# A change to a kernel

A Trainium2 kernel in Tile for eight cores. Each change is traced through the code before it is run; then its result is given, and at the end why.

## The inputs

From the reference program:

~~~python
D_MODEL = 1024
BATCH = 1
SEQ = 1024
DEPTH = 1
CONV_CH = D_MODEL // 2
CONV_WIDTH = 31
DA_HEADS = 4
DA_HEAD_DIM = 64
DA_V_DIM = 2 * DA_HEAD_DIM
ATTN_W = DA_HEADS * DA_V_DIM
N_BRANCH = 2
COL_CONV = 2 * CONV_CH
COL_Q = DA_HEADS * 2 * DA_HEAD_DIM
COL_K = DA_HEADS * 2 * DA_HEAD_DIM
COL_V = ATTN_W
COL_GATE = N_BRANCH * D_MODEL
IN_COLS = COL_CONV + COL_Q + COL_K + COL_V + COL_GATE
N_GROUPS = 4
EXPERTS_PER_GROUP = 8
N_EXPERTS = N_GROUPS * EXPERTS_PER_GROUP
TOP_K_IN_GROUP = 2
D_EXPERT = D_MODEL // 2
Q_BLOCK = 128
ROW_BLOCK = 128
EPS = 1e-6
kernel_name = "hybrid_conv_diffattn_hmoe_block"
_drawn_inputs = setup_float32
def setup_float32(seed: int = 0) -> dict:
    key = jax.random.key(0)
    ks = jax.random.split(key, 26)
    f32 = jnp.float32
    def nrm(k, shape, scale):
        return jax.random.normal(k, shape, f32) * scale
    L, D, C = DEPTH, D_MODEL, CONV_CH
    return {
        "x": nrm(ks[0], (BATCH, SEQ, D), 1.0),
        "attn_norm_g": 1.0 + nrm(ks[1], (L, D), 0.05),
        "w_in": nrm(ks[2], (L, D, IN_COLS), D ** -0.5),
        "conv_dw_w": nrm(ks[3], (L, CONV_WIDTH, C), CONV_WIDTH ** -0.5),
        "conv_dw_b": nrm(ks[4], (L, C), 0.02),
        "conv_ln_g": 1.0 + nrm(ks[5], (L, C), 0.05),
        "conv_ln_b": nrm(ks[6], (L, C), 0.02),
        "w_conv_out": nrm(ks[7], (L, C, D), C ** -0.5),
        "q_norm_g": 1.0 + nrm(ks[8], (L, DA_HEAD_DIM), 0.05),
        "k_norm_g": 1.0 + nrm(ks[9], (L, DA_HEAD_DIM), 0.05),
        "lambda_q1": nrm(ks[10], (L, DA_HEAD_DIM), 0.1),
        "lambda_k1": nrm(ks[11], (L, DA_HEAD_DIM), 0.1),
        "lambda_q2": nrm(ks[12], (L, DA_HEAD_DIM), 0.1),
        "lambda_k2": nrm(ks[13], (L, DA_HEAD_DIM), 0.1),
        "subln_g": 1.0 + nrm(ks[14], (L, DA_V_DIM), 0.05),
        "w_attn_out": nrm(ks[15], (L, ATTN_W, D), ATTN_W ** -0.5),
        "w_out": nrm(ks[16], (L, D, D), D ** -0.5),
        "ffn_norm_g": 1.0 + nrm(ks[17], (L, D), 0.05),
        "w_router_group": nrm(ks[18], (L, D, N_GROUPS), D ** -0.5),
        "b_router_group": nrm(ks[19], (L, N_GROUPS), 0.01),
        "w_router_expert": nrm(ks[20], (L, D, N_EXPERTS), D ** -0.5),
        "b_router_expert": nrm(ks[21], (L, N_EXPERTS), 0.01),
        "w_gate_e": nrm(ks[22], (L, N_EXPERTS, D, D_EXPERT), D ** -0.5),
        "w_up_e": nrm(ks[23], (L, N_EXPERTS, D, D_EXPERT), D ** -0.5),
        "w_down_e": nrm(ks[24], (L, N_EXPERTS, D_EXPERT, D), D_EXPERT ** -0.5),
    }
def setup_float32(seed=0):
    import zlib
    import numpy as np
    out = dict(_drawn_inputs(seed))
    spreads = {}
    factors = {'conv_ln_b': 3.378, 'lambda_q1': 4.68, 'b_router_group': 5.086, 'b_router_expert': 4.785}
    for name, (base, spread) in spreads.items():
        noise = np.random.default_rng([zlib.crc32(name.encode()), seed]).standard_normal(out[name].shape)
        drawn = base * np.exp(spread * noise) if base else spread * noise
        out[name] = __import__('jax').numpy.asarray(drawn.astype(out[name].dtype))
    for name, factor in factors.items():
        out[name] = (out[name] * factor).astype(out[name].dtype)
    return out
def setup_inputs():
    return {k: jnp.asarray(v).astype(jnp.bfloat16) for k, v in setup_float32(0).items()}
~~~

## The kernel

This version passes the check below.

~~~python
import concourse.bass as bass
from concourse import mybir
from concourse.kernels.custom_comms.mesh import (
    tile_mesh_allgather_device,
    tile_mesh_alltoall_device,
    tile_mesh_einops_device,
)
from concourse.masks import make_identity
BF = mybir.dt.bfloat16
F32 = mybir.dt.float32
I32 = mybir.dt.int32
U32 = mybir.dt.uint32
A = mybir.ActivationFunctionType
OP = mybir.AluOpType
AX = mybir.AxisListType
G8 = [list(range(8))]
EPS = 1e-6
NB = 8
def input_shard_spec():
    e = ("core_a", "core_b", "hbm")
    return {
        "w_gate_e": (None, e, None, None),
        "w_up_e": (None, e, None, None),
        "w_down_e": (None, e, None, None),
        "conv_dw_w": (None, None, e),
        "conv_dw_b": (None, e),
    }
def kernel(tc, ins, outs):
    nc = tc.nc
    pid = nc.sync.partition_id()
    V, S, PE, PL = nc.vector, nc.scalar, nc.tensor, nc.gpsimd
    with (
        tc.sbuf_pool(name="const", bufs=1) as cp,
        tc.sbuf_pool(name="big", bufs=1) as bp,
        tc.sbuf_pool(name="wts", bufs=1) as wp,
        tc.sbuf_pool(name="work", bufs=2) as wk,
        tc.psum_pool(name="ps", bufs=1) as pp,
        tc.tile_pool(name="dram", bufs=1, space=bass.MemoryType.DRAM) as dp,
    ):
        def bank(shape, tag, bufs, dt=F32):
            return pp.tile(shape, dt, name="ps_" + tag, tag=tag, bufs=bufs)
        w_in = ins["w_in"][0]
        xin = ins["x"][0]
        x = bp.tile([128, NB, 1024], BF, name="x", offset=0)
        wall = bp.tile([128, 8, 384], BF, name="wall", offset=32768)
        wgt = bp.tile([128, 8, 256], BF, name="wgt", offset=38912)
        def wcol(off, n):
            return w_in[:, bass.ds(off, n)].rearrange("(k p) f -> p k f", p=128)
        def ldx(b):
            nc.sync.dma_start(out=x[:, b, :], in_=xin[b * 128:(b + 1) * 128, :])
        rows = cp.tile([32, 128], BF, name="rows")
        V.memset(rows[:], 0.0)
        S.dma_start(out=rows[0:8, :], in_=ins["attn_norm_g"][0].rearrange("(k p) -> k p", p=128))
        ldx(0)
        ldx(1)
        nc.sync.dma_start(out=wall[:, :, 0:64], in_=wcol(1024 + pid * 64, 64))
        nc.sync.dma_start(out=wall[:, :, 64:128], in_=wcol(1536 + pid * 64, 64))
        nc.sync.dma_start(out=wall[:, :, 192:320], in_=wcol(2048 + (pid // 2) * 128, 128))
        nc.sync.dma_start(out=wall[:, :, 128:192], in_=wcol(pid * 64, 64))
        nc.sync.dma_start(out=wall[:, :, 320:384], in_=wcol(512 + pid * 64, 64))
        for b in range(2, 8):
            ldx(b)
        bc = cp.tile([128, 6, 64], BF, name="bc")
        for i, n in enumerate(["q_norm_g", "k_norm_g"]):
            S.dma_start(out=bc[:, i, :], in_=ins[n][0].partition_broadcast(128))
        cw = cp.tile([32, 128], BF, name="cw")
        V.memset(cw[:], 0.0)
        S.dma_start(out=cw[0:31, 0:64], in_=ins["conv_dw_w"][0])
        S.dma_start(out=cw[1:31, 64:128], in_=ins["conv_dw_w"][0, 0:30, :])
        dwb = cp.tile([1, 64], BF, name="dwb")
        S.dma_start(out=dwb[:], in_=ins["conv_dw_b"][:, :])
        PL.dma_start(out=rows[8:16, :], in_=ins["ffn_norm_g"][0].rearrange("(k p) -> k p", p=128))
        PL.dma_start(out=rows[16:20, :], in_=ins["conv_ln_g"][0].rearrange("(k p) -> k p", p=128))
        PL.dma_start(out=rows[20:24, :], in_=ins["conv_ln_b"][0].rearrange("(k p) -> k p", p=128))
        PL.dma_start(out=rows[24:25, :], in_=ins["subln_g"][:, :])
        for i, n in enumerate(["lambda_q1", "lambda_k1", "lambda_q2", "lambda_k2"]):
            PL.dma_start(out=bc[:, 2 + i, :], in_=ins[n][0].partition_broadcast(128))
        br = cp.tile([128, 36], BF, name="br")
        PL.dma_start(out=br[:, 0:4], in_=ins["b_router_group"][0].partition_broadcast(128))
        PL.dma_start(out=br[:, 4:36], in_=ins["b_router_expert"][0].partition_broadcast(128))
        nc.sync.dma_start(out=wgt[:], in_=wcol(2560 + pid * 256, 256))
        xo = wp.tile([128, 1024], BF, name="xo")
        nc.sync.dma_start(out=xo[:], in_=xin[bass.ds(pid * 128, 128), :])
        wco = bp.tile([128, 4, 1024], BF, name="wco", offset=98304)
        nc.sync.dma_start(out=wco[:], in_=ins["w_conv_out"][0].rearrange("(k p) f -> p k f", p=128))
        wao = bp.tile([128, 4, 1024], BF, name="wao", offset=106496)
        nc.sync.dma_start(out=wao[:], in_=ins["w_attn_out"][0].rearrange("(k p) f -> p k f", p=128))
        wout = bp.tile([128, 8, 1024], BF, name="wout", offset=114688)
        nc.sync.dma_start(out=wout[:], in_=ins["w_out"][0].rearrange("(k p) f -> p k f", p=128))
        wr = wp.tile([128, 8, 36], BF, name="wr")
        nc.sync.dma_start(out=wr[:, :, 0:4], in_=ins["w_router_group"][0].rearrange("(k p) f -> p k f", p=128))
        nc.sync.dma_start(out=wr[:, :, 4:36], in_=ins["w_router_expert"][0].rearrange("(k p) f -> p k f", p=128))
        GO = {0: (48, 56, 64), 1: (72, 80, 88), 2: (40, 32, 24), 3: (0, 8, 16)}
        weg, weu, wed = [], [], []
        ident = cp.tile([128, 128], BF, name="ident")
        make_identity(nc, ident[:])
        ones = cp.tile([128, 128], BF, name="ones")
        V.memset(ones[:], 1.0)
        tri = cp.tile([128, 128], BF, name="tri")
        PL.affine_select(out=tri[:], in_=ones[:], pattern=[[1, 128]], compare_op=OP.is_ge,
                         fill=0.0, base=0, channel_multiplier=-1)
        stri = cp.tile([128, 128], BF, name="stri")
        PL.affine_select(out=stri[:], in_=ones[:], pattern=[[1, 128]], compare_op=OP.is_ge,
                         fill=0.0, base=-1, channel_multiplier=-1)
        negh = cp.tile([128, 16], F32, name="negh")
        V.memset(negh[:], -0.5)
        iota1 = cp.tile([128, 128], F32, name="iota1")
        PL.iota(iota1[:], [[1, 128]], base=1, channel_multiplier=0, allow_small_or_imprecise_dtypes=True)
        iota1b = cp.tile([128, 128], BF, name="iota1b")
        V.tensor_copy(iota1b[:], iota1[:])
        pcol = cp.tile([128, 1], F32, name="pcol")
        PL.iota(pcol[:], [[0, 1]], base=0, channel_multiplier=1, allow_small_or_imprecise_dtypes=True)
        def rsq(out, ssq, n, scale):
            t = wk.tile([128, n], F32, name="rsq_t", tag=f"rsq{n}")
            PL.tensor_scalar(out=t[:], in0=ssq, scalar1=scale, scalar2=EPS, op0=OP.mult, op1=OP.add)
            PL.tensor_tensor(out=out, in0=t[:], in1=negh[:, 0:n], op=OP.pow)
        gat = cp.tile([128, 8], F32, name="gat")
        pt = bank([128, 8], "t", 2, BF)
        PE.transpose(pt[:], rows[0:8, :], ident[0:8, 0:8])
        V.tensor_copy(gat[:], pt[:])
        def fold(w, c0, c1):
            for k in range(8):
                V.tensor_scalar_mul(w[:, k, c0:c1], w[:, k, c0:c1], gat[:, k:k + 1])
        fold(wall, 0, 384)
        def late_consts():
            pt = bank([128, 32], "t", 2, BF)
            PE.transpose(pt[:], rows[:], ident[0:32, 0:32])
            V.tensor_copy(gcol[:], pt[:])
            V.tensor_scalar_mul(gcolh[:], gcol[:], 0.5)
            V.tensor_scalar_mul(subg[:], gcol[:, 24:25], 0.8)
            V.tensor_tensor(out=lp[:], in0=bc[:, 2:6:2, :], in1=bc[:, 3:6:2, :], op=OP.mult)
            V.tensor_reduce(out=ls[:], in_=lp[:], axis=AX.X, op=OP.add)
            S.activation(le[:], ls[:], A.Exp)
            V.tensor_tensor(out=nlam[:], in0=le[:, 1:2], in1=le[:, 0:1], op=OP.subtract)
            V.tensor_scalar_add(nlam[:], nlam[:], -0.2)
            fold(wgt, 0, 256)
        gcol = cp.tile([128, 32], F32, name="gcol")
        gcolh = cp.tile([128, 32], F32, name="gcolh")
        subg = cp.tile([128, 1], F32, name="subg")
        cwt = cp.tile([128, 32], F32, name="cwt")
        wd = cp.tile([128, 16, 64], BF, name="wd")
        id2 = cp.tile([128, 64], BF, name="id2")
        def conv_consts():
            pt2 = bank([128, 32], "t", 2, BF)
            PE.transpose(pt2[:], cw[:], ident[0:32, 0:32])
            V.tensor_copy(cwt[:], pt2[:])
            V.tensor_copy(id2[0:64, :], ident[0:64, 0:64])
            V.tensor_copy(id2[64:128, :], ident[64:128, 64:128])
            for i in range(16):
                j = 30 - 2 * i
                V.tensor_scalar(out=wd[:, i, :], in0=id2[:], scalar1=cwt[:, j:j + 1], scalar2=0.5,
                                op0=OP.mult, op1=OP.mult)
        gqk = cp.tile([128, 64], F32, name="gqk")
        V.scalar_tensor_tensor(out=gqk[:], in0=bc[:, 0, :], scalar=0.125, in1=bc[:, 1, :], op0=OP.mult, op1=OP.mult)
        gmax = cp.tile([128, 1], F32, name="gmax")
        V.tensor_reduce(out=gmax[:], in_=gqk[:], axis=AX.X, op=OP.max, apply_absolute_value=True)
        nbound = cp.tile([128, 1], F32, name="nbound")
        V.tensor_scalar_mul(nbound[:], gmax[:], -64.0)
        lp = cp.tile([128, 2, 64], F32, name="lp")
        ls = cp.tile([128, 2], F32, name="ls")
        le = cp.tile([128, 2], F32, name="le")
        nlam = cp.tile([128, 1], F32, name="nlam")
        hT = bp.tile([128, 8, 1024], BF, name="hT", offset=16384)
        qkT = wp.tile([64, NB, 2, 128], BF, name="qkT", tag="tqk")
        va = wp.tile([128, NB, 193], BF, name="va")
        V.memset(va[:, :, 192:193], 1.0)
        y2 = wp.tile([128, 33 + 1024], BF, name="y2")
        V.memset(y2[:, 0:33], 0.0)
        osend = bp.tile([128, NB, 128], F32, name="osend", offset=0)
        csend = wp.tile([128, NB, 64], BF, name="csend")
        gsend = bp.tile([128, NB, 256], BF, name="gsend", offset=43008)
        ssx = cp.tile([128, 8], F32, name="ssx")
        msx = cp.tile([128, 8], F32, name="msx")
        ems = cp.tile([128, 8], F32, name="ems")
        rx = cp.tile([128, 8], F32, name="rx")
        rxh = cp.tile([128, 8], F32, name="rxh")
        ssq = cp.tile([128, 16], F32, name="ssq")
        rqk = cp.tile([128, 16], F32, name="rqk")
        cps = bank([128, NB, 64], "c", 1)
        pj = {}
        prs = {}
        ths = {}
        def st_t(b):
            p = bank([128, 8, 128], "t", 2, BF)
            for k in range(8):
                PE.transpose(p[:, k, :], x[:, b, k * 128:(k + 1) * 128], ident[:])
            V.tensor_copy(hT[:, :, b * 128:(b + 1) * 128], p[:])
            junk = wk.tile([128, 1024], BF, name="junk", tag="ba")
            c = slice(b, b + 1)
            S.activation(junk[:], x[:, b, :], A.Square, accum_out=ssx[:, c])
            PL.tensor_scalar(out=msx[:, c], in0=ssx[:, c], scalar1=1.0 / 1024, scalar2=EPS, op0=OP.mult, op1=OP.add)
            PL.tensor_tensor(out=rx[:, c], in0=msx[:, c], in1=negh[:, 0:1], op=OP.pow)
            PL.tensor_scalar(out=rxh[:, c], in0=rx[:, c], scalar1=0.5, scalar2=None, op0=OP.mult)
            PL.tensor_scalar(out=ems[:, c], in0=msx[:, c], scalar1=EPS, scalar2=None, op0=OP.mult)
        def st_p(b):
            p = bank([128, 384], "m", 2)
            pj[b] = p
            for k in range(8):
                PE.matmul(p[:], hT[:, k, b * 128:(b + 1) * 128], wall[:, k, :], start=(k == 0), stop=(k == 7))
            sq = wk.tile([128, 128], BF, name="sq")
            for i in range(2):
                S.activation(sq[:, i * 64:(i + 1) * 64], p[:, i * 64:(i + 1) * 64], A.Square,
                             accum_out=ssq[:, 2 * b + i:2 * b + i + 1])
            c = slice(2 * b, 2 * b + 2)
            t = wk.tile([128, 2], F32, name="tqk")
            PL.tensor_scalar(out=t[:], in0=ssq[:, c], scalar1=1.0 / 64, scalar2=ems[:, b:b + 1], op0=OP.mult, op1=OP.add)
            PL.tensor_tensor(out=rqk[:, c], in0=t[:], in1=negh[:, 0:2], op=OP.pow)
            th = wk.tile([128, 64], BF, name="th")
            S.activation(th[:], p[:, 320:384], A.Tanh, scale=rxh[:, b:b + 1])
            S.mul(va[:, b, 0:192], p[:, 128:320], rx[:, b:b + 1])
            ths[b] = th
        def st_c(b):
            p = pj.pop(b)
            th = ths.pop(b)
            yy = wk.tile([128, 2, 64], BF, name="yy")
            V.scalar_tensor_tensor(out=yy[:], in0=th[:].unsqueeze(1).to_broadcast([128, 2, 64]), scalar=1.0,
                                   in1=va[:, b, 0:64].unsqueeze(1).to_broadcast([128, 2, 64]), op0=OP.add, op1=OP.mult)
            qk = wk.tile([128, 2, 64], BF, name="qk")
            V.scalar_tensor_tensor(out=qk[:, 0, :], in0=p[:, 0:64], scalar=rqk[:, 2 * b:2 * b + 1], in1=gqk[:],
                                   op0=OP.mult, op1=OP.mult)
            V.tensor_scalar_mul(qk[:, 1, :], p[:, 64:128], rqk[:, 2 * b + 1:2 * b + 2])
            p2 = bank([128, 3, 128], "t", 2, BF)
            PE.transpose(p2[:, 2, :], yy[:].rearrange("p a c -> p (a c)"), ident[:])
            PE.transpose(p2[0:64, 0, :], qk[:, 0, :], ident[:])
            PE.transpose(p2[0:64, 1, :], qk[:, 1, :], ident[:])
            V.tensor_copy(qkT[:, b, :, :], p2[0:64, 0:2, :])
            V.tensor_copy(y2[0:64, 32 + b * 128:160 + b * 128], p2[0:64, 2, :])
            V.tensor_copy(y2[64:128, 33 + b * 128:161 + b * 128], p2[64:128, 2, :])
        def st_s(b):
            pr = wk.tile([128, NB, 128], BF, name="pr", tag="pr")
            prs[b] = pr
            for g in range(0, b + 1, 4):
                n = min(4, b + 1 - g)
                s = bank([128, 4, 128], "s", 2)
                for j in range(n):
                    PE.matmul(s[:, j, :], qkT[:, g + j, 1, :], qkT[:, b, 0, :], start=True, stop=True)
                S.activation(pr[:, g:g + n, :], s[:, 0:n, :], A.Exp, bias=nbound[:])
            V.tensor_tensor(out=pr[:, b, :], in0=pr[:, b, :], in1=tri[:], op=OP.mult)
        def st_o(b):
            pr = prs.pop(b)
            o = bank([128, 129], "o", 1)
            for kb in range(b + 1):
                PE.matmul(o[:], pr[:, kb, :], va[:, kb, 64:193], start=(kb == 0), stop=(kb == b))
            rl = wk.tile([128, 1], F32, name="rl")
            V.reciprocal(rl[:], o[:, 128:129])
            V.tensor_scalar_mul(osend[:, b, :], o[:, 0:128], rl[:])
        def st_v(b):
            for i in range(16):
                c0 = 32 + b * 128 - 2 * i
                PE.matmul(cps[:, b, :], y2[:, c0:c0 + 128], wd[:, i, :], start=(i == 0), stop=False,
                          skip_group_check=True)
            PE.matmul(cps[:, b, :], ones[0:1, :], dwb[:], start=False, stop=True, skip_group_check=True)
        def st_g(b):
            p = bank([128, 256], "m", 2)
            for k in range(8):
                PE.matmul(p[:], hT[:, k, b * 128:(b + 1) * 128], wgt[:, k, :], start=(k == 0), stop=(k == 7))
            S.activation(gsend[:, b, :], p[:], A.Tanh, scale=rxh[:, b:b + 1])
        crecv = wp.tile([128, 8, 64], BF, name="crecv")
        st_t(0)
        for i in range(10):
            if i + 1 < 8:
                st_t(i + 1)
            if i < 8:
                st_p(i)
            if i == 1:
                conv_consts()
            if i == 2:
                late_consts()
            if 0 <= i - 1 < 8:
                st_c(i - 1)
            if 0 <= i - 2 < 8:
                st_v(i - 2)
            if i == 9:
                V.tensor_copy(csend[:], cps[:])
                tile_mesh_alltoall_device(tc, crecv[:], csend[:], "R p S c -> S p R c", replica_groups=G8)
            if 0 <= i - 1 < 8:
                st_s(i - 1)
            if 0 <= i - 2 < 8:
                st_o(i - 2)
        orecv = bp.tile([128, 8, 128], F32, name="orecv", offset=32*1024)
        tile_mesh_alltoall_device(tc, orecv[:], osend[:], "R p S c -> S p R c", replica_groups=G8)
        for b in range(8):
            st_g(b)
        grecv = wp.tile([128, 8, 256], BF, name="grecv", tag="t4")
        tile_mesh_alltoall_device(tc, grecv[:], gsend[:], "R p S c -> S p R c", replica_groups=G8)
        for e in range(4):
            og, ou, od_ = GO[e]
            weg.append(bp.tile([128, 8, 512], BF, name=f"weg{e}", offset=og * 1024))
            nc.sync.dma_start(out=weg[e][:], in_=ins["w_gate_e"][0, e].rearrange("(k p) f -> p k f", p=128))
            weu.append(bp.tile([128, 8, 512], BF, name=f"weu{e}", offset=ou * 1024))
            nc.sync.dma_start(out=weu[e][:], in_=ins["w_up_e"][0, e].rearrange("(k p) f -> p k f", p=128))
            wed.append(bp.tile([128, 4, 1024], BF, name=f"wed{e}", offset=od_ * 1024))
            nc.sync.dma_start(out=wed[e][:], in_=ins["w_down_e"][0, e].rearrange("(k p) f -> p k f", p=128))
        cr = crecv[:].rearrange("p r c -> p (r c)")
        st = wk.tile([128, 6], F32, name="st")
        V.bn_stats(st[:], cr)
        mv = wk.tile([128, 2], F32, name="mv")
        V.bn_aggr(mv[:], st[:])
        rc = wk.tile([128, 1], F32, name="rc")
        rsq(rc[:], mv[:, 1:2], 1, 1.0)
        cn = wk.tile([128, 512], BF, name="cn")
        V.tensor_scalar(out=cn[:], in0=cr, scalar1=mv[:, 0:1], scalar2=rc[:], op0=OP.subtract, op1=OP.mult)
        pc = bank([128, 4, 128], "t", 2, BF)
        for k in range(4):
            PE.transpose(pc[:, k, :], cn[:, k * 128:(k + 1) * 128], ident[:])
        cT = wp.tile([128, 4, 128], BF, name="cT")
        for k in range(4):
            tt = wk.tile([128, 128], BF, name="tt")
            S.activation(tt[:], pc[:, k, :], A.Tanh, scale=gcolh[:, 16 + k:17 + k], bias=gcolh[:, 20 + k:21 + k])
            zz = wk.tile([128, 128], BF, name="zz")
            V.tensor_scalar(out=zz[:], in0=pc[:, k, :], scalar1=gcol[:, 16 + k:17 + k], scalar2=gcol[:, 20 + k:21 + k],
                            op0=OP.mult, op1=OP.add)
            V.scalar_tensor_tensor(out=cT[:, k, :], in0=tt[:], scalar=1.0, in1=zz[:], op0=OP.add, op1=OP.mult)
        od = wk.tile([128, 4, 128], F32, name="od", tag="fa")
        V.scalar_tensor_tensor(out=od[:], in0=orecv[:, 1:8:2, :], scalar=nlam[:], in1=orecv[:, 0:8:2, :],
                               op0=OP.mult, op1=OP.add)
        od2 = wk.tile([128, 4, 128], F32, name="od2", tag="fb", bufs=1)
        S.activation(od2[:], od[:], A.Square)
        so = wk.tile([128, 4], F32, name="so")
        V.tensor_reduce(out=so[:], in_=od2[:], axis=AX.X, op=OP.add)
        ro = wk.tile([128, 4], F32, name="ro")
        rsq(ro[:], so[:], 4, 1.0 / 128)
        on = wk.tile([128, 4, 128], BF, name="on")
        V.tensor_tensor(out=on[:], in0=od[:], in1=ro[:].unsqueeze(2).to_broadcast([128, 4, 128]), op=OP.mult)
        pa = bank([128, 4, 128], "t", 2, BF)
        for k in range(4):
            PE.transpose(pa[:, k, :], on[:, k, :], ident[:])
        aT = wp.tile([128, 4, 128], BF, name="aT")
        V.tensor_scalar_mul(aT[:], pa[:], subg[:])
        gv = grecv[:].rearrange("p r c -> p (r c)")
        mg = wp.tile([128, 1024], BF, name="mg", tag="ta")
        mT = wp.tile([128, 8, 128], BF, name="mT", tag="tb")
        for hf in range(2):
            sl = slice(hf * 512, (hf + 1) * 512)
            pc2 = bank([128, 512], "m", 2)
            for k in range(4):
                PE.matmul(pc2[:], cT[:, k, :], wco[:, k, sl], start=(k == 0), stop=(k == 3))
            pa2 = bank([128, 512], "s", 2)
            for k in range(4):
                PE.matmul(pa2[:], aT[:, k, :], wao[:, k, sl], start=(k == 0), stop=(k == 3))
            m0 = wk.tile([128, 512], F32, name="m0", tag="fa")
            V.scalar_tensor_tensor(out=m0[:], in0=gv[:, sl], scalar=1.0, in1=pc2[:], op0=OP.add, op1=OP.mult)
            m1 = wk.tile([128, 512], F32, name="m1", tag="fb", bufs=1)
            V.scalar_tensor_tensor(out=m1[:], in0=gv[:, 1024 + hf * 512:1024 + (hf + 1) * 512], scalar=1.0, in1=pa2[:],
                                   op0=OP.add, op1=OP.mult)
            V.scalar_tensor_tensor(out=mg[:, sl], in0=m0[:], scalar=0.5, in1=m1[:], op0=OP.mult, op1=OP.add)
            pm = bank([128, 4, 128], "t", 2, BF)
            for k in range(4):
                PE.transpose(pm[:, k, :], mg[:, hf * 512 + k * 128:hf * 512 + (k + 1) * 128], ident[:])
            S.copy(mT[:, hf * 4:hf * 4 + 4, :], pm[:])
        x2 = wp.tile([128, 1024], F32, name="x2")
        s2 = wk.tile([128, 2], F32, name="s2")
        junk2 = wk.tile([128, 1024], BF, name="junk2", tag="ba")
        for hf in range(2):
            sl = slice(hf * 512, (hf + 1) * 512)
            px = bank([128, 512], "m", 2)
            for k in range(8):
                PE.matmul(px[:], mT[:, k, :], wout[:, k, sl], start=(k == 0), stop=(k == 7))
            V.scalar_tensor_tensor(out=x2[:, sl], in0=px[:], scalar=0.5, in1=xo[:, sl], op0=OP.mult, op1=OP.add)
            S.activation(junk2[:, sl], x2[:, sl], A.Square, accum_out=s2[:, hf:hf + 1])
        s2t = wk.tile([128, 1], F32, name="s2t")
        V.tensor_tensor(out=s2t[:], in0=s2[:, 0:1], in1=s2[:, 1:2], op=OP.add)
        r2 = wk.tile([128, 1], F32, name="r2")
        rsq(r2[:], s2t[:], 1, 1.0 / 1024)
        h2 = wp.tile([128, 1024], BF, name="h2")
        V.tensor_scalar_mul(h2[:], x2[:], r2[:])
        h2d = dp.tile([1024, 1024], BF, name="h2d")
        tile_mesh_allgather_device(tc, h2d[:], h2[:], "R p f -> S (R p) f", replica_groups=G8)
        wrf = wp.tile([128, 8, 36], F32, name="wrf")
        for k in range(8):
            V.tensor_scalar_mul(wrf[:, k, :], wr[:, k, :], gcol[:, 8 + k:9 + k])
        identf = cp.tile([128, 128], F32, name="identf")
        V.tensor_copy(identf[:], ident[:])
        h2T = wp.tile([128, 8, 128], F32, name="h2T", tag="t4")
        for q in range(2):
            ph = bank([128, 4, 128], "s", 2, F32)
            for k in range(4):
                PE.transpose(ph[:, k, :], x2[:, (q * 4 + k) * 128:(q * 4 + k + 1) * 128], identf[:])
            V.tensor_copy(h2T[:, q * 4:q * 4 + 4, :], ph[:])
        pl = bank([128, 36], "m", 2)
        for k in range(8):
            PE.matmul(pl[:], h2T[:, k, :], wrf[:, k, :], start=(k == 0), stop=(k == 7))
        lg = wp.tile([128, 40], F32, name="lg")
        V.memset(lg[:, 4:8], -1e30)
        V.scalar_tensor_tensor(out=lg[:, 0:4], in0=pl[:, 0:4], scalar=r2[:], in1=br[:, 0:4], op0=OP.mult, op1=OP.add)
        V.scalar_tensor_tensor(out=lg[:, 8:40], in0=pl[:, 4:36], scalar=r2[:], in1=br[:, 4:36], op0=OP.mult, op1=OP.add)
        gm = wk.tile([128, 8], F32, name="gm")
        V.max(gm[:], lg[:, 0:8])
        gi = wk.tile([128, 8], U32, name="gi")
        V.max_index(gi[:], gm[:], lg[:, 0:8])
        gif = wk.tile([128, 1], F32, name="gif")
        V.tensor_copy(gif[:], gi[:, 0:1])
        iota8 = cp.tile([128, 4, 8], F32, name="iota8")
        PL.iota(iota8[:], [[1, 4], [0, 8]], base=0, channel_multiplier=0, allow_small_or_imprecise_dtypes=True)
        iota32 = cp.tile([128, 32], F32, name="iota32")
        PL.iota(iota32[:], [[1, 32]], base=0, channel_multiplier=0, allow_small_or_imprecise_dtypes=True)
        ngm = wk.tile([128, 1], F32, name="ngm")
        V.tensor_scalar_mul(ngm[:], gm[:, 0:1], -1.0)
        ge = wk.tile([128, 4], F32, name="ge")
        gs = wk.tile([128, 1], F32, name="gs")
        S.activation(ge[:], lg[:, 0:4], A.Exp, bias=ngm[:], accum_out=gs[:])
        mk = wk.tile([128, 32], F32, name="mk")
        V.tensor_scalar(out=mk[:], in0=iota8[:].rearrange("p a b -> p (a b)"), scalar1=gif[:], scalar2=-1e30,
                        op0=OP.not_equal, op1=OP.mult)
        le2 = wk.tile([128, 32], F32, name="le2")
        V.tensor_tensor(out=le2[:], in0=mk[:], in1=lg[:, 8:40], op=OP.add)
        em = wk.tile([128, 8], F32, name="em")
        V.max(em[:], le2[:])
        ei = wk.tile([128, 8], U32, name="ei")
        V.max_index(ei[:], em[:], le2[:])
        eif = wk.tile([128, 2], F32, name="eif")
        V.tensor_copy(eif[:], ei[:, 0:2])
        nem = wk.tile([128, 1], F32, name="nem")
        V.tensor_scalar_mul(nem[:], em[:, 0:1], -1.0)
        e2 = wk.tile([128, 1], F32, name="e2")
        S.activation(e2[:], em[:, 1:2], A.Exp, bias=nem[:])
        den = wk.tile([128, 1], F32, name="den")
        V.scalar_tensor_tensor(out=den[:], in0=e2[:], scalar=1.0, in1=gs[:], op0=OP.add, op1=OP.mult)
        w1 = wk.tile([128, 1], F32, name="w1")
        V.reciprocal(w1[:], den[:])
        w2 = wk.tile([128, 1], F32, name="w2")
        V.tensor_tensor(out=w2[:], in0=w1[:], in1=e2[:], op=OP.mult)
        wa = wk.tile([128, 32], F32, name="wa")
        V.tensor_scalar(out=wa[:], in0=iota32[:], scalar1=eif[:, 0:1], scalar2=w1[:], op0=OP.is_equal, op1=OP.mult)
        wb = wk.tile([128, 32], F32, name="wb")
        V.tensor_scalar(out=wb[:], in0=iota32[:], scalar1=eif[:, 1:2], scalar2=w2[:], op0=OP.is_equal, op1=OP.mult)
        wsd = wp.tile([128, 8, 4], F32, name="wsd")
        V.tensor_tensor(out=wsd[:].rearrange("p a b -> p (a b)"), in0=wa[:], in1=wb[:], op=OP.add)
        wl = wp.tile([128, 8, 4], F32, name="wl")
        tile_mesh_alltoall_device(tc, wl[:], wsd[:], "R p S c -> S p R c", replica_groups=G8)
        m = wk.tile([128, 8, 4], BF, name="m")
        V.tensor_scalar(out=m[:], in0=wl[:], scalar1=0.0, scalar2=None, op0=OP.is_gt)
        cum = wk.tile([128, 9, 4], BF, name="cum")
        V.memset(cum[:, 0, :], 0.0)
        for b in range(8):
            V.tensor_tensor(out=cum[:, b + 1, :], in0=cum[:, b, :], in1=m[:, b, :], op=OP.add)
        pq = bank([128, 36], "m", 2)
        PE.matmul(pq[:, 0:32], stri[:], m[:].rearrange("p a b -> p (a b)"), start=True, stop=False, skip_group_check=True)
        PE.matmul(pq[:, 0:32], ones[:], cum[:, 0:8, :].rearrange("p a b -> p (a b)"), start=False, stop=True,
                  skip_group_check=True)
        pos = wp.tile([128, 32], F32, name="pos")
        V.scalar_tensor_tensor(out=pos[:], in0=pq[:, 0:32], scalar=1.0, in1=m[:].rearrange("p a b -> p (a b)"),
                               op0=OP.add, op1=OP.mult)
        vals = wp.tile([128, 8, 4, 4], BF, name="vals")
        V.tensor_copy(vals[:, :, :, 0], pcol[:].unsqueeze(2).to_broadcast([128, 8, 4]))
        for b in range(8):
            V.memset(vals[:, b, :, 1], float(b + 1))
        V.tensor_copy(vals[:, :, :, 2], wl[:])
        V.tensor_tensor(out=vals[:, :, :, 3], in0=wl[:], in1=vals[:, :, :, 2], op=OP.subtract)
        yd = dp.tile([1152, 1024], BF, name="yd")
        dump = cp.tile([128, 1], F32, name="dump")
        PL.iota(dump[:], [[0, 1]], base=1152, channel_multiplier=1, allow_small_or_imprecise_dtypes=True)
        zero = wp.tile([128, 1024], BF, name="zero")
        V.memset(zero[:], 0.0)
        for b in range(8):
            nc.sync.dma_start(out=yd[b * 128:(b + 1) * 128, :], in_=zero[:])
        for e in range(4):
            oh = wk.tile([128, 8, 128], BF, name="oh", tag="bb")
            for b in range(8):
                V.tensor_scalar(out=oh[:, b, :], in0=iota1b[:], scalar1=pos[:, b * 4 + e:b * 4 + e + 1], scalar2=None,
                                op0=OP.is_equal)
            pi = bank([128, 4], "c", 1)
            for b in range(8):
                PE.matmul(pi[:], oh[:, b, :], vals[:, b, e, :], start=(b == 0), stop=(b == 7))
            si = wk.tile([128, 4], F32, name="si")
            V.tensor_copy(si[:], pi[:])
            idf = wk.tile([128, 1], F32, name="idf")
            V.scalar_tensor_tensor(out=idf[:], in0=si[:, 1:2], scalar=128.0, in1=si[:, 0:1], op0=OP.mult, op1=OP.add)
            ids = wk.tile([128, 1], I32, name="ids")
            V.tensor_scalar_add(ids[:], idf[:], -128.0)
            emp = wk.tile([128, 1], F32, name="emp")
            V.scalar_tensor_tensor(out=emp[:], in0=si[:, 1:2], scalar=0.0, in1=dump[:], op0=OP.is_equal, op1=OP.mult)
            sid = wk.tile([128, 1], I32, name="sid")
            V.scalar_tensor_tensor(out=sid[:], in0=idf[:], scalar=-128.0, in1=emp[:], op0=OP.add, op1=OP.add)
            wsl = wk.tile([128, 1], F32, name="wsl")
            V.scalar_tensor_tensor(out=wsl[:], in0=si[:, 2:3], scalar=1.0, in1=si[:, 3:4], op0=OP.mult, op1=OP.add)
            V.tensor_scalar_mul(wsl[:], wsl[:], 0.5)
            xe = wk.tile([128, 1024], BF, name="xe", tag="ba")
            PL.memset(xe[:], 0.0)
            PL.indirect_dma_start(out=xe[:], out_offset=None, in_=h2d[:],
                                  in_offset=bass.IndirectOffsetOnAxis(ap=ids[:].bitcast(U32), axis=0),
                                  bounds_check=1023, oob_is_err=False)
            pe_ = bank([128, 8, 128], "t", 2, BF)
            for k in range(8):
                PE.transpose(pe_[:, k, :], xe[:, k * 128:(k + 1) * 128], ident[:])
            xT = wk.tile([128, 8, 128], BF, name="xT", tag="bb")
            V.tensor_tensor(out=xT[:], in0=pe_[:], in1=gcol[:, 8:16].unsqueeze(2).to_broadcast([128, 8, 128]), op=OP.mult)
            pg = bank([128, 4, 128], "m", 2)
            for f in range(4):
                for k in range(8):
                    PE.matmul(pg[:, f, :], weg[e][:, k, f * 128:(f + 1) * 128], xT[:, k, :], start=(k == 0), stop=(k == 7))
            pu = bank([128, 4, 128], "s", 2)
            for f in range(4):
                for k in range(8):
                    PE.matmul(pu[:, f, :], weu[e][:, k, f * 128:(f + 1) * 128], xT[:, k, :], start=(k == 0), stop=(k == 7))
            tg = wk.tile([128, 4, 128], BF, name="tg")
            S.activation(tg[:], pg[:], A.Tanh, scale=0.5)
            sg = wk.tile([128, 4, 128], F32, name="sg", tag="fa")
            V.scalar_tensor_tensor(out=sg[:], in0=tg[:], scalar=1.0, in1=pg[:], op0=OP.add, op1=OP.mult)
            hid = wk.tile([128, 4, 128], BF, name="hid")
            V.tensor_tensor(out=hid[:], in0=sg[:], in1=pu[:], op=OP.mult)
            ye = wk.tile([128, 1024], BF, name="ye", tag="pr")
            for hf in range(2):
                py = bank([128, 512], "o", 1)
                for f in range(4):
                    PE.matmul(py[:], hid[:, f, :], wed[e][:, f, hf * 512:(hf + 1) * 512], start=(f == 0), stop=(f == 3))
                S.mul(ye[:, hf * 512:(hf + 1) * 512], py[:], wsl[:])
            PL.indirect_dma_start(out=yd[:], out_offset=bass.IndirectOffsetOnAxis(ap=sid[:].bitcast(U32), axis=0),
                                  in_=ye[:], in_offset=None, bounds_check=1151, oob_is_err=True, compute_op=OP.add)
        rs = wp.tile([128, 1024], BF, name="rs", tag="ta")
        tile_mesh_einops_device(tc, rs[:], yd[0:1024, :], reduce="R (S p) f -> S p f", op=OP.add, replica_groups=G8)
        fo = wp.tile([128, 1024], BF, name="fo", tag="tb")
        V.tensor_tensor(out=fo[:], in0=rs[:], in1=x2[:], op=OP.add)
        fin = bp.tile([128, 8, 1024], BF, name="fin", offset=114688)
        tile_mesh_allgather_device(tc, fin[:], fo[:], "R p f -> S p R f", replica_groups=G8)
        nc.sync.dma_start(out=outs[0][0].rearrange("(r p) f -> p r f", p=128), in_=fin[:])
~~~

## The check

Each version is built for the chip and then run in the instruction-level simulator with its race detector on. The run must end, and the outputs must be finite and agree with the reference within bounds. A version can fail by a data race, a semaphore race, a deadlock, NaN or inf, wrong values, a read of memory that it has not written, or a refusal by the build. The simulator fills memory that was never written with NaN and refuses most reads of bytes that still belong to an earlier tile. Tile gives a tile its slot at its first write; tiles of one tag take their slots in the order in which the code first writes them, while other ready work may be reordered; a deadlock over slots is found when the kernel is built.

## Change 1, to the kernel above

~~~diff
--- before.py
+++ after.py
@@ -55,9 +55,9 @@
         ldx(1)
         nc.sync.dma_start(out=wall[:, :, 0:64], in_=wcol(1024 + pid * 64, 64))
         nc.sync.dma_start(out=wall[:, :, 64:128], in_=wcol(1536 + pid * 64, 64))
+        nc.sync.dma_start(out=wall[:, :, 320:384], in_=wcol(512 + pid * 64, 64))
+        nc.sync.dma_start(out=wall[:, :, 128:192], in_=wcol(pid * 64, 64))
         nc.sync.dma_start(out=wall[:, :, 192:320], in_=wcol(2048 + (pid // 2) * 128, 128))
-        nc.sync.dma_start(out=wall[:, :, 128:192], in_=wcol(pid * 64, 64))
-        nc.sync.dma_start(out=wall[:, :, 320:384], in_=wcol(512 + pid * 64, 64))
         for b in range(2, 8):
             ldx(b)
         bc = cp.tile([128, 6, 64], BF, name="bc")
@@ -67,8 +67,8 @@
         V.memset(cw[:], 0.0)
         S.dma_start(out=cw[0:31, 0:64], in_=ins["conv_dw_w"][0])
         S.dma_start(out=cw[1:31, 64:128], in_=ins["conv_dw_w"][0, 0:30, :])
-        dwb = cp.tile([1, 64], BF, name="dwb")
-        S.dma_start(out=dwb[:], in_=ins["conv_dw_b"][:, :])
+        dwb = cp.tile([128, 64], BF, name="dwb")
+        PL.dma_start(out=dwb[:], in_=ins["conv_dw_b"][0].partition_broadcast(128))
         PL.dma_start(out=rows[8:16, :], in_=ins["ffn_norm_g"][0].rearrange("(k p) -> k p", p=128))
         PL.dma_start(out=rows[16:20, :], in_=ins["conv_ln_g"][0].rearrange("(k p) -> k p", p=128))
         PL.dma_start(out=rows[20:24, :], in_=ins["conv_ln_b"][0].rearrange("(k p) -> k p", p=128))
@@ -118,10 +118,6 @@
         pt = bank([128, 8], "t", 2, BF)
         PE.transpose(pt[:], rows[0:8, :], ident[0:8, 0:8])
         V.tensor_copy(gat[:], pt[:])
-        def fold(w, c0, c1):
-            for k in range(8):
-                V.tensor_scalar_mul(w[:, k, c0:c1], w[:, k, c0:c1], gat[:, k:k + 1])
-        fold(wall, 0, 384)
         def late_consts():
             pt = bank([128, 32], "t", 2, BF)
             PE.transpose(pt[:], rows[:], ident[0:32, 0:32])
@@ -133,7 +129,7 @@
             S.activation(le[:], ls[:], A.Exp)
             V.tensor_tensor(out=nlam[:], in0=le[:, 1:2], in1=le[:, 0:1], op=OP.subtract)
             V.tensor_scalar_add(nlam[:], nlam[:], -0.2)
-            fold(wgt, 0, 256)
+            V.tensor_scalar_mul(wgt[:], wgt[:], 0.5)
         gcol = cp.tile([128, 32], F32, name="gcol")
         gcolh = cp.tile([128, 32], F32, name="gcolh")
         subg = cp.tile([128, 1], F32, name="subg")
@@ -152,6 +148,8 @@
                                 op0=OP.mult, op1=OP.mult)
         gqk = cp.tile([128, 64], F32, name="gqk")
         V.scalar_tensor_tensor(out=gqk[:], in0=bc[:, 0, :], scalar=0.125, in1=bc[:, 1, :], op0=OP.mult, op1=OP.mult)
+        gqe = cp.tile([128, 64], F32, name="gqe")
+        V.tensor_scalar_mul(gqe[:], gqk[:], EPS ** -0.5)
         gmax = cp.tile([128, 1], F32, name="gmax")
         V.tensor_reduce(out=gmax[:], in_=gqk[:], axis=AX.X, op=OP.max, apply_absolute_value=True)
         nbound = cp.tile([128, 1], F32, name="nbound")
@@ -171,9 +169,7 @@
         gsend = bp.tile([128, NB, 256], BF, name="gsend", offset=43008)
         ssx = cp.tile([128, 8], F32, name="ssx")
         msx = cp.tile([128, 8], F32, name="msx")
-        ems = cp.tile([128, 8], F32, name="ems")
         rx = cp.tile([128, 8], F32, name="rx")
-        rxh = cp.tile([128, 8], F32, name="rxh")
         ssq = cp.tile([128, 16], F32, name="ssq")
         rqk = cp.tile([128, 16], F32, name="rqk")
         cps = bank([128, NB, 64], "c", 1)
@@ -184,14 +180,13 @@
             p = bank([128, 8, 128], "t", 2, BF)
             for k in range(8):
                 PE.transpose(p[:, k, :], x[:, b, k * 128:(k + 1) * 128], ident[:])
-            V.tensor_copy(hT[:, :, b * 128:(b + 1) * 128], p[:])
+            V.tensor_tensor(out=hT[:, :, b * 128:(b + 1) * 128], in0=p[:],
+                            in1=gat[:].unsqueeze(2).to_broadcast([128, 8, 128]), op=OP.mult)
             junk = wk.tile([128, 1024], BF, name="junk", tag="ba")
             c = slice(b, b + 1)
-            S.activation(junk[:], x[:, b, :], A.Square, accum_out=ssx[:, c])
-            PL.tensor_scalar(out=msx[:, c], in0=ssx[:, c], scalar1=1.0 / 1024, scalar2=EPS, op0=OP.mult, op1=OP.add)
+            S.activation(junk[:], x[:, b, :], A.Square, scale=0.03125, accum_out=ssx[:, c])
+            PL.tensor_scalar(out=msx[:, c], in0=ssx[:, c], scalar1=EPS, scalar2=None, op0=OP.add)
             PL.tensor_tensor(out=rx[:, c], in0=msx[:, c], in1=negh[:, 0:1], op=OP.pow)
-            PL.tensor_scalar(out=rxh[:, c], in0=rx[:, c], scalar1=0.5, scalar2=None, op0=OP.mult)
-            PL.tensor_scalar(out=ems[:, c], in0=msx[:, c], scalar1=EPS, scalar2=None, op0=OP.mult)
         def st_p(b):
             p = bank([128, 384], "m", 2)
             pj[b] = p
@@ -199,14 +194,14 @@
                 PE.matmul(p[:], hT[:, k, b * 128:(b + 1) * 128], wall[:, k, :], start=(k == 0), stop=(k == 7))
             sq = wk.tile([128, 128], BF, name="sq")
             for i in range(2):
-                S.activation(sq[:, i * 64:(i + 1) * 64], p[:, i * 64:(i + 1) * 64], A.Square,
+                S.activation(sq[:, i * 64:(i + 1) * 64], p[:, i * 64:(i + 1) * 64], A.Square, scale=0.125 * EPS ** -0.5,
                              accum_out=ssq[:, 2 * b + i:2 * b + i + 1])
             c = slice(2 * b, 2 * b + 2)
             t = wk.tile([128, 2], F32, name="tqk")
-            PL.tensor_scalar(out=t[:], in0=ssq[:, c], scalar1=1.0 / 64, scalar2=ems[:, b:b + 1], op0=OP.mult, op1=OP.add)
+            PL.tensor_scalar(out=t[:], in0=ssq[:, c], scalar1=msx[:, b:b + 1], scalar2=None, op0=OP.add)
             PL.tensor_tensor(out=rqk[:, c], in0=t[:], in1=negh[:, 0:2], op=OP.pow)
             th = wk.tile([128, 64], BF, name="th")
-            S.activation(th[:], p[:, 320:384], A.Tanh, scale=rxh[:, b:b + 1])
+            S.activation(th[:], p[:, 320:384], A.Tanh, scale=rx[:, b:b + 1])
             S.mul(va[:, b, 0:192], p[:, 128:320], rx[:, b:b + 1])
             ths[b] = th
         def st_c(b):
@@ -216,9 +211,10 @@
             V.scalar_tensor_tensor(out=yy[:], in0=th[:].unsqueeze(1).to_broadcast([128, 2, 64]), scalar=1.0,
                                    in1=va[:, b, 0:64].unsqueeze(1).to_broadcast([128, 2, 64]), op0=OP.add, op1=OP.mult)
             qk = wk.tile([128, 2, 64], BF, name="qk")
-            V.scalar_tensor_tensor(out=qk[:, 0, :], in0=p[:, 0:64], scalar=rqk[:, 2 * b:2 * b + 1], in1=gqk[:],
+            V.scalar_tensor_tensor(out=qk[:, 0, :], in0=p[:, 0:64], scalar=rqk[:, 2 * b:2 * b + 1], in1=gqe[:],
                                    op0=OP.mult, op1=OP.mult)
-            V.tensor_scalar_mul(qk[:, 1, :], p[:, 64:128], rqk[:, 2 * b + 1:2 * b + 2])
+            V.tensor_scalar(out=qk[:, 1, :], in0=p[:, 64:128], scalar1=rqk[:, 2 * b + 1:2 * b + 2],
+                            scalar2=EPS ** -0.5, op0=OP.mult, op1=OP.mult)
             p2 = bank([128, 3, 128], "t", 2, BF)
             PE.transpose(p2[:, 2, :], yy[:].rearrange("p a c -> p (a c)"), ident[:])
             PE.transpose(p2[0:64, 0, :], qk[:, 0, :], ident[:])
@@ -247,36 +243,40 @@
         def st_v(b):
             for i in range(16):
                 c0 = 32 + b * 128 - 2 * i
-                PE.matmul(cps[:, b, :], y2[:, c0:c0 + 128], wd[:, i, :], start=(i == 0), stop=False,
+                PE.matmul(cps[:, b, :], y2[:, c0:c0 + 128], wd[:, i, :], start=(i == 0), stop=(i == 15),
                           skip_group_check=True)
-            PE.matmul(cps[:, b, :], ones[0:1, :], dwb[:], start=False, stop=True, skip_group_check=True)
         def st_g(b):
             p = bank([128, 256], "m", 2)
             for k in range(8):
                 PE.matmul(p[:], hT[:, k, b * 128:(b + 1) * 128], wgt[:, k, :], start=(k == 0), stop=(k == 7))
-            S.activation(gsend[:, b, :], p[:], A.Tanh, scale=rxh[:, b:b + 1])
+            S.activation(gsend[:, b, :], p[:], A.Tanh, scale=rx[:, b:b + 1])
         crecv = wp.tile([128, 8, 64], BF, name="crecv")
-        st_t(0)
-        for i in range(10):
-            if i + 1 < 8:
-                st_t(i + 1)
-            if i < 8:
-                st_p(i)
-            if i == 1:
-                conv_consts()
-            if i == 2:
-                late_consts()
-            if 0 <= i - 1 < 8:
-                st_c(i - 1)
-            if 0 <= i - 2 < 8:
-                st_v(i - 2)
-            if i == 9:
-                V.tensor_copy(csend[:], cps[:])
-                tile_mesh_alltoall_device(tc, crecv[:], csend[:], "R p S c -> S p R c", replica_groups=G8)
-            if 0 <= i - 1 < 8:
-                st_s(i - 1)
-            if 0 <= i - 2 < 8:
-                st_o(i - 2)
+        V.tensor_scalar_mul(wall[:, :, 320:384], wall[:, :, 320:384], 0.5)
+        ET = mybir.EngineType
+        with tc.manual_schedule(engines={ET.PE, ET.Activation, ET.DVE, ET.Pool}):
+            st_t(0)
+            st_t(1)
+            for i in range(10):
+                if i < 8:
+                    st_p(i)
+                if i + 2 < 8:
+                    st_t(i + 2)
+                if i == 1:
+                    conv_consts()
+                if i == 2:
+                    late_consts()
+                if 0 <= i - 1 < 8:
+                    st_c(i - 1)
+                if 0 <= i - 2 < 8:
+                    st_v(i - 2)
+                if i == 9:
+                    V.tensor_tensor(out=csend[:], in0=cps[:], in1=dwb[:].unsqueeze(1).to_broadcast([128, NB, 64]),
+                                    op=OP.add)
+                if 0 <= i - 1 < 8:
+                    st_s(i - 1)
+                if 0 <= i - 2 < 8:
+                    st_o(i - 2)
+        tile_mesh_alltoall_device(tc, crecv[:], csend[:], "R p S c -> S p R c", replica_groups=G8)
         orecv = bp.tile([128, 8, 128], F32, name="orecv", offset=32*1024)
         tile_mesh_alltoall_device(tc, orecv[:], osend[:], "R p S c -> S p R c", replica_groups=G8)
         for b in range(8):
~~~

### Trace

1. The hunks, in the diff's order.
   - `wall` loads: the same five column ranges, in a new order (0:64, 64:128, 320:384, 128:192, 192:320).
   - `dwb`: `[1, 64]` becomes `[128, 64]`, loaded by a partition broadcast from the Pool queue.
   - `fold` and `fold(wall, ...)` are removed. In `late_consts`, `fold(wgt, ...)` becomes a multiply by 0.5.
   - `gqe` is new; `ems` and `rxh` are removed.
   - `st_t`: the PSUM copy becomes a multiply by `gat`, and Square gets scale 1/32.
   - `st_p`: Square scale 125, new `t`, Tanh scale `rx`.
   - `st_c`: the q and k scalings use `gqe` and 1000.
   - `st_v`: the bias matmul is dropped, and `stop` falls on i == 15.
   - `st_g`: scale `rx`.
   - The main loop: `wall[:, :, 320:384]` is halved, the loop sits inside `tc.manual_schedule` over PE, Activation, DVE and Pool, `st_t` runs two blocks ahead, `csend` adds `dwb`, and the conv all-to-all moves behind the loop.

2. `wall` loads and gains. The five ranges still cover 0:384 with unchanged sources: q, k, conv value, attention v, conv gate. Is the norm gain lost with `fold`? `hT` is now `p * gat`, with gat indexed by (partition, k), the same (p, k) index as the rows of `w_in`. Both `wall` and `wgt` products read `hT`, so the gain enters once. The operands are one PSUM bf16 tensor and one SBUF fp32 broadcast, written to SBUF; at most one input is from PSUM. `gat` is written by `V.tensor_copy(gat[:], pt[:])` before `st_t(0)`. Closed.

3. RMS of x. sum((x/32)^2) is sum(x^2)/1024, so `msx` = mean + EPS and `rx = msx^-0.5`. No remaining line names `ems` or `rxh`. Closed.

4. q/k norm. The old rqk is (mean p^2 + EPS*msx)^-0.5. The new `ssq` sums (0.125*1000*p)^2, which is 1e6*mean p^2; adding `msx` gives 1e6*(mean p^2 + 1e-6*msx). Its power -0.5 is the old value over 1000. q is multiplied by `gqe` = 1000*gqk and k by `EPS ** -0.5` = 1000. The results equal the old ones. For p near 1, `sq` holds about 15625, finite in bf16. `scalar1=msx[:, b:b+1]` is a [128, 1] fp32 operand written by `st_t(b)`, which is traced earlier. Closed by the algebra.

5. Gates. Half of the weights at columns 320:384 with scale `rx` equals full weights with `rxh`. The halving is written once, before the loop. `wgt` is halved once in `late_consts` at i = 2, before any `st_g`. Closed.

6. Conv bias. `cps` is 8*64*4 = 2048 bytes, one bank. Each `st_v(b)` is 16 consecutive matmuls with `start` at i = 0. The Trainium skill's PSUM page says that such a start clears bits over the whole bank but not data, so blocks already finished keep their sums. No group is interrupted by another in this bank. At i = 9 `st_v(7)` precedes the `csend` add, which reads one PSUM tensor and an SBUF broadcast. The local bias has 64 channels, matching c. Closed.

7. Rotating slots under fixed order. The PSUM tags c 1, t 2, m 2, s 2, o 1 make 8 banks.
   - Tag m: `st_p(2)` needs `p(0)` free, and `st_c(0)` ran at i = 1; at i = 7 `st_p(7)` needs `p(5)`, read in `st_c(5)` at i = 6.
   - `th` follows the same rule.
   - `pr`: `st_s(2)` at i = 3 needs `pr(0)`, read by `st_o(0)` at i = 2.
   - Each t tile is evacuated within its own stage.
   - At i = 9 the last `st_v` and `st_o` need nothing later.

   No cycle among the rotating tags.

8. Does any tile inside the ordered region need space of a tile with a later reader? The explicit offsets are:
   - `x` at 0, 8*1024*2 = 16384 bytes, so 0 to 16384.
   - `hT` at 16384 to 32768.
   - `wall` at 32768 to 38912.
   - `wgt` at 38912 to 43008.
   - `gsend` from 43008.
   - `osend` at `offset=0`, 8*128*4 = 4096 bytes, so 0 to 4096.

   `osend` lies on `x` blocks 0 and 1. Its first write is `V.tensor_scalar_mul(osend[:, b, :], o[:, 0:128], rl[:])` in `st_o(0)`, at i = 2.

9. Where are the readers of `x`? They are `PE.transpose(p[:, k, :], x[:, b, ...])` and the Square in `st_t(b)`. The prologue issues b = 0, 1; i = 0 issues b = 2; i = 1 b = 3; i = 2 b = 4; i = 3 b = 5; i = 4 b = 6; i = 5 b = 7. So `st_o(0)` at the end of i = 2 precedes `st_t(5)`, `st_t(6)` and `st_t(7)`. A tile is released after all its accessors, so `osend` obtains its bytes only after `st_t(7)` has read `x`.

10. Can those readers still run? On DVE the write of `osend[:, 0, :]` waits, and in fixed order the evacuation of `st_t(5)` comes behind it. On PE, `st_t(5)` and the transposes of `st_c(2)` can fill the two t banks, but neither is evacuated by the blocked DVE. `st_t(6)` then has no t slot, and `st_t(7)` is never reached. The release of `x` needs `st_t(7)`, and `st_t(7)` needs DVE past the `osend` write. That is a cycle.

11. Did the old code hold the same order in its text? Yes: `st_o(0)` at i = 2 and `st_t(7)` at i = 6. There, however, the scheduler was free to hold back the `osend` write and run later ready stages first. The `with tc.manual_schedule(engines=...)` line withdraws that freedom on PE, ACT, DVE and Pool. Could only the overlapped bytes matter, since `st_t(0)` and `st_t(1)` are done by then? That would need release by part of a tile, while the release is made per tile and depends on every accessor. The body of `manual_schedule` is left out; its name and its engine list indicate issue in written order.

12. Remaining places. `orecv` at 32 KiB covers `wall`, `wgt` and part of `gsend`; its write and the `st_g` calls come after the ordered block, where the scheduler is free as before. The moved `csend` exchange reads a completed `csend`. SBUF grows by 256 bytes for `gqe`, against 64 bytes less for `ems` and `rxh`.

13. Weighing. The arithmetic rewrites agree with the old results and the operands found are legal. The one fault is the wait of `osend` on the release of `x` inside a fixed order that puts the last readers of `x` later. It does not depend on timing and should surface when the slots are allocated at build. The residual doubt is how strictly the unseen `manual_schedule` keeps order. The forecast is a deadlock.

Verdict before the run: it deadlocks (chance of passing: 22 in 100).

### Result

The version deadlocked.

~~~text
concourse.bass_interp.DeadlockException: Deadlock detected!
Tile osend_211 (needed by I-435, InstTensorScalarPtr from kernel.py::242) is waiting for a slot of tag 'offset=0 bytes=4096 bufs=1 align_bytes=32' of pool 'big' (bufs=1); live tiles on the bytes of that tag's free slots: x_113.
Tile wed2_999 (needed by I-1000, InstDMACopy from kernel.py::293) is waiting for a slot of tag 'offset=24576 bytes=8192 bufs=1 align_bytes=32' of pool 'big' (bufs=1); live tiles on the bytes of that tag's free slots: hT_205.
Tile weu3_1003 (needed by I-1004, InstDMACopy from kernel.py::291) is waiting for a slot of tag 'offset=8192 bytes=8192 bufs=1 align_bytes=32' of pool 'big' (bufs=1); live tiles on the bytes of that tag's free slots: x_113.
Tile wed3_1005 (needed by I-1006, InstDMACopy from kernel.py::293) is waiting for a slot of tag 'offset=16384 bytes=8192 bufs=1 align_bytes=32' of pool 'big' (bufs=1); live tiles on the bytes of that tag's free slots: hT_205.
If tiles on the same bytes must be live at the same time, give one of them other bytes, for example with offset= or a larger ring window.
Core 0, ins I-463, InstTensorTensor from kernel.py::183 deadlocked waiting for instruction I-435, InstTensorScalarPtr from kernel.py::242 to start in instruction I-463
Core 0, ins I-469, InstTensorScalarPtr from kernel.py::211 deadlocked waiting for instruction I-463, InstTensorTensor from kernel.py::183 to start in instruction I-469
Core 0, ins I-471, InstTensorScalarPtr from kernel.py::214 deadlocked waiting for instruction I-469, InstTensorScalarPtr from kernel.py::211 to start in instruction I-471
Core 0, ins I-472, InstTensorScalarPtr from kernel.py::216 deadlocked waiting for instruction I-471, InstTensorScalarPtr from kernel.py::214 to start in instruction I-472
Core 0, ins I-474, InstMatmult from kernel.py::219 deadlocked waiting for instruction I-469, InstTensorScalarPtr from kernel.py::211 to complete in instruction I-474
[cut]
~~~

## Trying a fix

Steps 8 to 10 found this fault: osend_211, first written by I-435 (line 242), waits for x_113, and I-463 (line 183), an `st_t` evacuation, waits behind I-435. The wed2, weu3 and wed3 lines follow from it. Give `osend` bytes unused until the loop ends.

~~~diff
--- before.py
+++ after.py
@@ -165,5 +165,5 @@
         y2 = wp.tile([128, 33 + 1024], BF, name="y2")
         V.memset(y2[:, 0:33], 0.0)
-        osend = bp.tile([128, NB, 128], F32, name="osend", offset=0)
+        osend = bp.tile([128, NB, 128], F32, name="osend", offset=94208)
         csend = wp.tile([128, NB, 64], BF, name="csend")
         gsend = bp.tile([128, NB, 256], BF, name="gsend", offset=43008)
~~~

`osend` now covers 94208 to 98304, the upper half of wed1 (90112 to 98304) and below `wco`. Nothing is written there before `st_o(0)`, so the ordered loop meets no live tile, and the pool does not grow. The load of wed1 now waits for the exchange that reads `osend`, which needs no weight. A second cycle in the fixed order, or a numerical fault, could still show; steps 2 to 7 make both unlikely. Chance of passing: 86 in 100.

The patched version passed the check.

The run confirms the cause: with `osend` moved to 94208 the deadlock is gone, and steps 2 to 7 are borne out as far as the check reaches (the patched version was not run on a chip). The patch cures the fault for the check and keeps every line of the change. It moves one wait: the load of `wed[1]` waits for the exchange that reads `osend`, and `weg[3]` at offset 0 no longer does.

## Why change 1 failed

The rule that decides the case is Tile's: a tile placed by offset takes its bytes only after the last use of an older tile on them, and the older tile is released whole. Before the change the scheduler was free to order the later reads of `x` ahead of the `osend` write. The ordered block removed that freedom on DVE. That `manual_schedule` holds the written order is borne out by the message.

On a chip. The build stops while the instructions are being ordered, so no program exists and nothing reaches a chip.

The trace in hindsight. The forecast was right. Steps 8 to 10 decided it, and the result settles the doubts of steps 11 and 13 about the left-out body of `manual_schedule` and release by whole tile.

Step 10 is right about the cycle but wrong about how PE stops. The transposes of `st_c(2)` read `yy` and `qk`, which DVE writes behind the blocked `osend` write, so they cannot run and fill a t bank. The message shows the matmul I-474 of line 219, the transpose of `yy`, waiting for I-469 to complete. In the written order PE stands there before `st_t(6)`, so a lack of t slots is not what stops it.

Step 12 is wrong about `orecv`: its 8 × 128 × 4 = 4096 bytes run from 32768 to 36864, so it lies on part of `wall` alone and reaches neither `wgt` nor `gsend`. The forecast does not rest on this. The step also leaves out the expert weights placed on `x` and `hT`, of which the message lists `wed2`, `weu3` and `wed3` as waiting after the same stop.

The trace named no second fault, and the patched version, which keeps the arithmetic closed in steps 2 to 6, showed none.

To carry over. When a change fixes the issue order of engines, check each tile whose explicit offset overlaps an older tile: no use of any part of the older tile may depend on that first write, directly or through other work, be it by data, by a slot or by an engine's fixed order, since the older tile is released whole.
